# A change to a kernel

A Trainium2 kernel in raw Bass. Each change is traced through the code before it is run; then its result is given, and at the end why.

## The inputs

From the reference program:

~~~python
D_MODEL = 1024
BATCH = 1
SEQ = 256
DEPTH = 4
DEC_BATCH = 8
DEC_SEQ = 8
PAST_LEN = 1024
PAGE_SIZE = 128
N_MIXERS = 4
NL_CONV = (DEPTH + 3) // 4
NL_SWA = (DEPTH + 2) // 4
NL_POOL = (DEPTH + 1) // 4
NL_MLA = DEPTH // 4
D_FF = 4 * D_MODEL
CONV_WIDTH = 3
SWA_GROUPS = ((128, 1), (512, 4), (2048, 16))
N_SWA_GROUPS = 3
SWA_HEADS = 8
SWA_HEAD_DIM = 64
SWA_WIDTH = SWA_HEADS * SWA_HEAD_DIM
SWA_BLK = 128
SWA_SCALE = SWA_HEAD_DIM ** -0.5
POOL_WINDOWS = (2, 4, 8, 16)
POOL_GROUP = D_MODEL // 4
POOL_HIST = 15
MLA_HEADS = 8
Q_LORA = 384
KV_LORA = 256
QK_NOPE = 128
QK_ROPE = 64
V_DIM = 128
MLA_BLK = 128
MLA_SCALE = (QK_NOPE + QK_ROPE) ** -0.5
ROPE_BASE = 10000.0
EPS = 1e-6
NEG = -1e30
kernel_name = 'hybrid_conv_dilswa_pool_mla_adaln_step'
~~~

The reference program's inputs, by name, type and shape:

~~~text
x_prompt: float32 [1, 256, 1024]
x_sample: float32 [8, 8, 1024]
state_conv: float32 [1, 8, 2, 1024]
state_swa0: float32 [1, 8, 128, 2, 8, 64]
state_swa1: float32 [1, 8, 512, 2, 8, 64]
state_swa2: float32 [1, 8, 1024, 2, 8, 64]
state_pool: float32 [1, 8, 15, 1024]
cache_mla: float32 [1, 80, 128, 320]
page_table: int32 [8, 8]
c_prompt: float32 [1, 1024]
c_sample: float32 [8, 1024]
ada_w: float32 [4, 1024, 6144]
ada_b: float32 [4, 6144]
norm1_g: float32 [4, 1024]
norm2_g: float32 [4, 1024]
mlp_w1: float32 [4, 1024, 4096]
mlp_w2: float32 [4, 4096, 1024]
conv_w_in: float32 [1, 1024, 3072]
conv_k: float32 [1, 3, 1024]
conv_w_out: float32 [1, 1024, 1024]
swa_w_qkv: float32 [1, 1024, 4608]
swa_qn_g: float32 [1, 3, 64]
swa_kn_g: float32 [1, 3, 64]
swa_w_o: float32 [1, 512, 1024]
pool_w: float32 [1, 4, 256, 256]
pool_scale: float32 [1, 1024]
mla_w_qa: float32 [1, 1024, 384]
mla_g_qa: float32 [1, 384]
mla_w_qb: float32 [1, 384, 1536]
mla_w_kva: float32 [1, 1024, 320]
mla_g_kva: float32 [1, 256]
mla_w_kvb: float32 [1, 256, 2048]
mla_g_qn: float32 [1, 128]
mla_g_kn: float32 [1, 128]
mla_g_qr: float32 [1, 64]
mla_g_kr: float32 [1, 64]
mla_w_o: float32 [1, 1024, 1024]
~~~

## The kernel

This version passes the check below. Parts that the changes do not touch are left out, as marked.

~~~python
from contextlib import ExitStack
import numpy as np
# ... lines 3 to 8 stand in the diff
AX_X = mybir.AxisListType.X
P = 128
D = 1024
KD = D // P
TP = 256
NS, SS = 8, 8
TS = NS * SS
T = TP + TS
# ... lines 17 to 30 left out
LORA, ROPE, NOPE, VD, QL = 256, 64, 128, 128, 384
# ... lines 32 to 35 left out
RING = 4
SLOT = 2048
NCH = {"ada": [0] * 96}
for _l, _m in enumerate(({"conv_in": [2] * 12, "conv_out": [2] * 4},
# ... lines 40 to 42 left out
    NCH.update(_m)
    NCH[f"mlp1_{_l}"] = [2] * 16
    NCH[f"mlp2_{_l}"] = [0, 0, 0, 2] * 4
    if _l == 3:
        _out, _m1, _m2 = NCH.pop("mla_out"), NCH.pop("mlp1_3"), NCH.pop("mlp2_3")
        NCH.update({"mla_v": "resident", "mla_k": "resident", "mla_out": _out, "mlp1_3": _m1, "mlp2_3": _m2})
RESIDENT = {"mla_v": 4, "mla_k": 8}
UNIT0, CHUNK0, EARLY0 = {}, {}, {}
_u = _c = _e = 0
for _name, _k in NCH.items():
    UNIT0[_name], CHUNK0[_name], EARLY0[_name] = _u, _c, _e
# ... lines 54 to 59 left out
for _name, _k in (("ident", P), ("ones", P), ("halves", P), ("swa_prompt", 2 * G * TP), ("swa_old", OLD_BLOCKS * SS),
                  ("swa_new", NS * G * SS), ("mla_new", NS * SS), ("causal", P), ("cos", T), ("sin", T), ("rot", ROPE),
                  ("pool_rc", 4 * 16), ("eps", 1)):
    TAB[_name] = slice(_n, _n + _k)
# ... lines 64 to 72 left out
def tables():
# ... lines 74 to 80 left out
    for b in range(2):
        for g, (w, r) in enumerate(SWA):
# ... lines 83 to 95 left out
    for n in range(NS):
        for k in range(SS):
            for q in range(k, SS):
                lat[n * SS + k, n, q] = 0.0
                for g, (w, r) in enumerate(SWA):
# ... lines 101 to 105 left out
    half = ROPE // 2
    inv = (np.float32(10000.0) ** (-np.arange(half, dtype=np.float32) / np.float32(half))).astype(np.float32)
# ... lines 108 to 112 left out
    for i in range(half):
        rot[half + i, i] = -1.0
        rot[i, half + i] = 1.0
    t[:ROPE, TAB["rot"]] = rot
    for g, w in enumerate(POOL_W):
# ... lines 118 to 121 left out
        self.eng, self.sem, self.base, self.k = eng, sem, 0, 0
# ... lines 123 to 128 left out
    def enter(self, i, per):
        self.base0, self.per = self.base + self.k, per
        self.base, self.k = self.base0 + i * per, 0
    def leave(self, rounds):
        assert self.k == self.per, (self.k, self.per)
        self.base, self.k = self.base0 + rounds * self.per, 0
def build(nc, A, O):
# ... lines 136 to 141 stand in the diff
                sems[name] = ctx.enter_context(nc.semaphore(name))
# ... lines 143 to 159 stand in the diff
            n = int(np.prod(shape))
            a = taken[0] if at is None else at
            if at is None:
                taken[0] += n
            assert a + n <= WORK, (a, n)
            names = "abcd"[:len(shape)]
            return work[:, a:a + n].rearrange(f"p ({' '.join(names)}) -> p {' '.join(names)}",
                                              **dict(zip(names, shape)))
        x_in, vec_in, c_in = area(3, D), area(3, P), area(D)
        cv_in, cv_b, cv_c, cv_v = area(D), area(KD, T), area(KD, T), area(KD, T)
        cv_p = area(KD, 2 + TP)
# ... lines 171 to 177 stand in the diff
        sw_k, sw_v = area(12, T), area(3, G * SWA_W)
        both = taken[0]
        sw_sq, sw_s, sw_pT, sw_m = area(4, T), area(2, G * TP), area(2, 6, P), area(2, 4)
        taken[0] = both
        sd_q = area(12, NS, 2, SS)
        sd_K = [area(OLD_BLOCKS, SWA_W), area(OLD_BLOCKS, SWA_W, at=0)]
        sd_V, sd_KT = area(OLD_BLOCKS, SWA_W), area(2, OLD_BLOCKS * P)
        sd_S, sd_P, sd_m = area(S_BLOCKS, 64), area(S_BLOCKS, 64), area(5, 64)
        sw_o = hT[:, 0:4, :]
        taken[0] = 0
        pl_p, pl_s = area(KD, HIST + TP), area(KD, NS, HIST + SS)
# ... lines 189 to 195 stand in the diff
        ml_lat, ml_rope, ml_tok, ml_qa = area(2, T), area(T), area(3, LAT), area(3, T)
        ml_sq, ml_rot = area(4, T), area(2, T)
        both = taken[0]
        ml_V, ml_k, ml_s = area(2, H, VD), area(H, TP), area(2, TP)
        ml_pT, ml_m = area(2, 2, P), area(2, 4)
        taken[0] = both
        md_q, md_qr = area(2, NS, H, SS), area(NS, H, SS)
        md_pg = [area(PAGES, LAT), area(PAGES, LAT, at=0)]
        md_lT, md_rT = area(2, PAGES, PAGE), area(PAGES, PAGE)
        md_sq, md_ss = area(H * NOPE), area(PAGES + 1, H)
        md_S, md_P, md_m = area(PAGES + 1, 64), area(PAGES + 1, 64), area(5, 64)
        md_o = area(2, H, TS)
        assert taken[0] <= WORK - 4096
        ml_o = hT
        y_out = area(3, D, at=10240)
# ... lines 211 to 217 left out
        bank = [ctx.enter_context(nc.psum_tensor(f"bank{i}", [P, 512], F32)) for i in range(8)]
        landed = [sem(f"weights_landed{i}") for i in range(RING)]
        acc_free = [sem(f"acc_free{i}") for i in range(4)]
        VEC_DMAS = 16
        stores = [0]
        def store(eng, dst, src):
            eng.dma_start(dst, src).then_inc(sem("stored"), 16)
            stores[0] += 1
        def wait_chunk(eng, phase, u, c):
            n = NCH[phase]
            if phase in RESIDENT:
                eng.wait_ge(sem("early_chunk_done"), EARLY0[phase] + c + 1)
            elif c == n[u] - 1:
                eng.wait_ge(sem("unit_done"), UNIT0[phase] + u + 1)
            else:
                eng.wait_ge(sem("early_chunk_done"), EARLY0[phase] + sum(x - 1 for x in n[:u] if x) + c + 1)
        def chunk_no(phase, u, c):
            return CHUNK0[phase] + c + (0 if phase in RESIDENT else sum(NCH[phase][:u]))
        def wait_read(eng, a):
            eng.wait_ge(acc_free[a % 4], a // 4 + 1)
        def wait_bank(eng, a):
            if a >= 4:
                eng.wait_ge(acc_free[a % 4], a // 4)
        def wait_banks(eng, phase):
            for a in range(CHUNK0[phase], CHUNK0[phase] + 4):
                wait_bank(eng, a)
        def mod_base(l, kind):
            return l * 48 + kind * 8
        block = ctx.enter_context(nc.Block())
        @block.sync
        def _(sp):
            sp.dma_start(x_in[:, 0:2, :], A["x_prompt"].rearrange("a (t p) d -> p (a t) d", p=P)).then_inc(sem("x_landed"), 16)
            sp.dma_start(x_in[0:TS, 2, :], A["x_sample"].rearrange("n s d -> (n s) d")).then_inc(sem("x_landed"), 16)
            def load(unit, slot, kc, cols, src, first=False):
                if not first:
                    sp.wait_ge(sem("unit_done"), unit - RING + 1)
                sp.dma_start(ring[:, slot, 0:kc * cols].rearrange("p (k c) -> p k c", k=kc), src)\
                  .then_inc(landed[slot], 16)
            ada = A["ada_w"].rearrange("l (k p) n -> l p k n", p=P)
            for u in range(24):
                load(u, u % RING, KD, 256, ada[0, :, :, u * 256:(u + 1) * 256], first=u < RING)
            with sp.Fori(1, DEPTH) as l:
                for u in range(24):
                    load(l * 24 + u, u % RING, KD, 256,
                         ada[bass.ds(l, 1), :, :, u * 256:(u + 1) * 256].rearrange("l p k n -> (l p) k n"))
            def plain(phase, w, n, kc=KD, cols=256, col0=0):
                v = w.rearrange("(k p) n -> p k n", p=P)
                for u in range(n):
                    U = UNIT0[phase] + u
                    c = col0 + u * cols
                    width = min(cols, v.shape[2] - c)
                    load(U, U % RING, kc, width, v[:, :, c:c + width])
            def mlp(l):
                b1, b2 = UNIT0[f"mlp1_{l}"], UNIT0[f"mlp2_{l}"]
# ... lines 272 to 288 left out
            def windows(n, kv, dst, done):
                def old(g):
                    return A[f"state_swa{g}"][0, bass.ds(n, 1)][:, :, kv]
                sp.dma_start(dst[:, 0, :], old(0).rearrange("n p h d -> (n p) (h d)")).then_inc(done, 16)
                sp.dma_start(dst[:, 1:5, :], old(1).rearrange("n (b p) h d -> (n p) b (h d)", p=P)).then_inc(done, 16)
                last = old(2).rearrange("n (b j r) h d -> (n b) j r (h d)", j=16, r=16)
                for b in range(4):
                    sp.dma_start(dst[:, 5 + b, :], last[b, :, 0:8, :]).then_inc(done, 16)
# ... lines 297 to 299 left out
            with sp.Fori(0, NS // 2 - 1) as i:
                for half in range(2):
                    n = 2 * i + half
                    sp.wait_ge(sem("swd_keys_turned"), 12 * n + 12)
                    windows(n + 2, 0, sd_K[half], sem(f"swa_K_landed{half}"))
# ... lines 305 to 309 left out
            U = UNIT0["pool"]
# ... lines 311 to 318 left out
            def pages(n, half):
                for j in range(PAGES):
                    phys = sp.value_load(pages_sb[0:1, bass.ds(n * PAGES + j, 1)], min_val=0, max_val=N_PHYS - 1)
                    sp.dma_start(md_pg[half][:, j, :], A["cache_mla"][0, bass.ds(phys, 1)].rearrange("a p e -> (a p) e"))\
                      .then_inc(sem(f"pages_landed{half}"), 16)
            pages(0, 0)
            pages(1, 1)
            with sp.Fori(1, NS // 2) as i:
                for half in range(2):
                    sp.wait_ge(sem("md_pv"), 2 * i + half - 1)
# ... lines 329 to 341 left out
        def _(gp):
            gp.memset(vec_in[0:64, 2, :], 0.0).then_inc(sem("vec_cleared"), 1)
            U = UNIT0["mlp1_0"]
            with gp.Fori(0, NS) as n:
                gp.wait_ge(sem("unit_done"), U + 4 * n)
                for g in range(G):
                    rows = SWA_KEEP[g]
                    lost = SWA_KEEP[g] + SS - O[f"swa{g}_s"].shape[2]
                    gp.dma_start(O[f"swa{g}_s"][0, bass.ds(n, 1), 0:rows - lost].rearrange("n l k h d -> (n l) (k h d)"),
                                 A[f"state_swa{g}"][0, bass.ds(n, 1), lost:rows].rearrange("n l k h d -> (n l) (k h d)"))\
                      .then_inc(sem("stored"), 16)
            stores[0] += G * NS
            store(gp, O["pool_s"][0, :, 0:HIST - SS], A["state_pool"][0, :, SS:HIST])
            gp.wait_ge(sem("conv_state_out"), 2)
            gp.dma_start(O["conv_p"].rearrange("a b r d -> (a b r) d"), cv_out[0:2, :]).then_inc(sem("conv_rows_stored"), 16)
            gp.dma_start(O["conv_s"].rearrange("a n r d -> (a n r) d"), cv_out[2:18, :]).then_inc(sem("conv_rows_stored"), 16)
            wait_banks(gp, "swa_out")
            for g in range(G):
                v = sw_v[:, :, g * SWA_W:(g + 1) * SWA_W]
                for t in range(2):
                    if g or t:
                        r0 = t * P if g else 0
                        gp.dma_start(O[f"swa{g}_p"][0, 0, r0:r0 + P, 1].rearrange("p h d -> p (h d)"), v[:, t, :])\
                          .then_inc(sem("values_stored"), 16)
                r0 = O[f"swa{g}_s"].shape[2] - SS
                gp.dma_start(O[f"swa{g}_s"][0, :, r0:r0 + SS, 1].rearrange("n s h d -> n s (h d)"), v[0:TS, 2, :])\
                  .then_inc(sem("values_stored"), 16)
            for i, (g, t) in enumerate(KEY_TILES):
                gp.wait_ge(sem("key_tile_copied"), i + 1)
                if t < 2:
                    r0 = t * P if g else 0
                    dst, rows = O[f"swa{g}_p"][0, 0, r0:r0 + P, 0].rearrange("p h d -> p (h d)"), P
                else:
                    r0 = O[f"swa{g}_s"].shape[2] - SS
                    dst, rows = O[f"swa{g}_s"][0, :, r0:r0 + SS, 0].rearrange("n s h d -> n s (h d)"), TS
                gp.dma_start(dst, sw_kt[0:rows, i % 2, :]).then_inc(sem(f"key_tile_stored{i % 2}"), 16)
            gp.wait_ge(sem("pool_state_out"), 4)
            gp.dma_start(O["pool_p"].rearrange("a b r d -> (a b r) d"), pl_out[P - HIST:P, 0, :]).then_inc(sem("pool_rows_stored"), 16)
            gp.dma_start(O["pool_s"][0, :, HIST - SS:HIST], pl_out[0:TS, 1, :]).then_inc(sem("pool_rows_stored"), 16)
            gp.wait_ge(sem("latent_tok"), 3)
            gp.dma_start(O["mla_p"].rearrange("a b (t p) e -> p (a b t) e", p=P), ml_tok[:, 0:2, :]).then_inc(sem("latent_rows_stored"), 16)
            gp.dma_start(O["mla_s"].rearrange("a n s e -> (a n s) e"), ml_tok[0:TS, 2, :]).then_inc(sem("latent_rows_stored"), 16)
            gp.wait_ge(sem("y_copied"), 6)
            store(gp, O["y_prompt"].rearrange("a (t p) d -> p (a t) d", p=P), y_out[:, 0:2, :])
            store(gp, O["y_sample"].rearrange("n s d -> (n s) d"), y_out[0:TS, 2, :])
            gp.wait_ge(sem("stored"), 16 * stores[0])
            for i in range(2):
                gp.wait_ge(sem(f"key_tile_stored{i}"), 16 * (len(KEY_TILES) // 2))
            gp.wait_ge(sem("values_stored"), 16 * len(KEY_TILES))
            for name in ("conv", "pool", "latent"):
                gp.wait_ge(sem(f"{name}_rows_stored"), 32)
        @block.scalar
        def _(act):
# ... lines 395 to 406 left out
            def vec_rows(row, n, src, col=0):
                act.dma_start(vec_in[row - 256:row - 256 + n, 2, col:col + src.shape[-1]], src).then_inc(vecs, 16)
# ... lines 409 to 418 left out
            vec_rows(VEC_GKR, 1, A["mla_g_kr"])
            act.wait_ge(sem("start_turned"), 1)
            act.activation(c_tmp[:, 0, :], bank[5][:, 0:KD * (1 + NS)], ACT.Exp, scale=-1.0).then_inc(sem("exp_c"), 1)
            with act.Fori(0, 12) as i:
                for p in range(2):
                    for b in range(2):
# ... lines 425 to 431 stand in the diff
                    act.activation(hT[:, k:k + 2, :], xT[:, k:k + 2, :], ACT.Square).then_inc(sem("squares"), 1)
                act.wait_ge(sem("norm_sum"), ni + 1)
                act.activation(rstd[:, 0, :], bank[4][:, 0:T], ACT.Sqrt, bias=tb("eps"), scale=1.0 / D).then_inc(sem("norm_std"), 1)
                for k in range(KD):
                    act.wait_ge(sem("normed"), KD * ni + k + 1)
# ... lines 437 to 442 stand in the diff
                act.activation(dst, bank[a % 4][0:m, 0:n], ACT.Copy).then_inc(acc_free[a % 4], 1)
            def rms(name, phase, chunks, items, sq, n=T):
                def root(i):
                    idx, m, width = items[i]
                    act.wait_ge(sem(f"{name}_summed"), i + 1)
                    if i >= 2:
# ... lines 449 to 452 left out
                for i, (u, c, m, dst) in enumerate(chunks):
# ... lines 454 to 461 left out
                    act.activation(dst, bank[a % 4][0:m, 0:n], ACT.Copy).then_inc(acc_free[a % 4], 1)
                for i in range(roots, len(items)):
                    root(i)
            def prompt_attention(name, s, pT, m, scale, blocks):
                for j in range(17):
# ... lines 467 to 471 left out
                    if j >= 1:
# ... lines 473 to 477 left out
                        flat = pT[:, i % 2, :, :].rearrange("p b q -> p (b q)")
                        w0 = min(nb, 4) * P
                        if nb > 4:
                            act.activation(flat[:, w0:nb * P], bank[5][:, 0:nb * P - w0], ACT.Copy)
                        act.activation(flat[:, 0:w0], bank[4][:, 0:w0], ACT.Copy).then_inc(sem(f"{name}_pT"), 1)
            def decode_exp(name, n, s, p, scale):
# ... lines 484 to 501 stand in the diff
                    k = 2 * u + c
                    copy_chunk("conv_in", u, c, (cv_b if k < KD else cv_c)[:, k % KD, :])
            act.wait_ge(sem("conv_state_turned"), 1)
            for i in range(2):
                act.activation(cv_out[0:18, i * 512:(i + 1) * 512], bank[6 + i][0:18, :], ACT.Copy)\
                   .then_inc(sem("conv_state_out"), 1)
            mlp(0)
            norm(2)
# ... lines 510 to 515 left out
            for i, (g, t) in enumerate(KEY_TILES):
# ... lines 517 to 520 left out
                act.activation(sw_kt[0:rows, i % 2, :], bank[6 + i % 2][0:rows, :], ACT.Copy).then_inc(sem("key_tile_copied"), 1)
            prompt_attention("swp", sw_s, sw_pT, sw_m, SWA_SCALE, lambda b: G * (b + 1))
            def swa_keys(n, between=None):
                for c in range(4):
                    if c >= 2 or not isinstance(n, int) or n > 0:
                        act.wait_ge(sem("swd_scored"), 4 * n + c - 1)
                    for i, (b0, nb) in enumerate(((0, 4), (4, 4), (8, 1))):
                        act.wait_ge(sem("swd_keys_turned"), 12 * n + 3 * c + i + 1)
                        act.activation(sd_KT[:, c % 2, b0 * P:(b0 + nb) * P], bank[4 + i][:, 0:nb * P], ACT.Copy)\
# ... lines 530 to 533 left out
            with act.Fori(0, NS - 1) as n:
# ... lines 535 to 538 left out
            act.dma_start(pl_in[0:NS * HIST, :], A["state_pool"].rearrange("a n r d -> (a n r) d")).then_inc(sem("pool_state_landed"), 16)
            act.dma_start(ml_kvb.rearrange("p k h e -> p k (h e)"), A["mla_w_kvb"][0].rearrange("(k p) n -> p k n", p=P))\
               .then_inc(sem("kvb_landed"), 16)
            norm(4)
            for i in range(4):
                act.wait_ge(sem("pool_state_turned"), i + 1)
                rows = P if i < 2 else TS
                act.activation(pl_out[0:rows, i // 2, (i % 2) * 512:(i % 2 + 1) * 512], bank[i][0:rows, :], ACT.Copy)\
# ... lines 547 to 549 left out
            norm(6)
# ... lines 551 to 555 left out
            for t in range(3):
                rows = P if t < 2 else TS
                act.wait_ge(sem("latent_turned"), t + 1)
                act.activation(ml_tok[0:rows, t, :], bank[4 + t % 2][0:rows, 0:LAT], ACT.Copy).then_inc(sem("latent_tok"), 1)
            for i in range(4):
# ... lines 561 to 563 left out
                act.activation(ml_V[:, t, 4 * q:4 * q + 4, :], bank[a % 4][:, :].rearrange("p (h d) -> p h d", h=4), ACT.Copy)\
                   .then_inc(acc_free[a % 4], 1)
            act.wait_ge(sem("qb_norm_done"), 16)
            rms("mk_norm", "mla_k", k_chunks, k_items, ml_sq, TP)
            for h in range(H):
                act.wait_ge(sem("wk_turned"), h + 1)
                act.activation(ml_wkT[:, h, :], bank[6 + h % 2][:, 0:LORA], ACT.Copy).then_inc(sem("wk_copied"), 1)
            prompt_attention("mlp", ml_s, ml_pT, ml_m, MLA_SCALE, lambda b: b + 1)
            def page_squares(k, first=False, j=0):
                act.wait_ge(sem("md_keys"), k + 2 if not first else 1)
                if not first:
                    act.wait_ge(sem("md_reduced"), k + 1)
                rows, b0 = (TS, 2) if first else (P, 2 * (j % 2))
                act.activation(md_sq[0:rows, 0:512], bank[b0][0:rows, :], ACT.Square)
                act.activation(md_sq[0:rows, 512:1024], bank[b0 + 1][0:rows, :], ACT.Square).then_inc(sem("md_squared"), 1)
            def mla_pages(n, between=None):
                for j in range(PAGES + 1):
                    if j < PAGES:
                        act.wait_ge(sem("md_turned"), PAGES * n + j + 1)
                        act.activation(md_lT[:, :, j, :], bank[6][:, 0:2 * P].rearrange("p (c k) -> p c k", c=2), ACT.Copy)
                        act.activation(md_rT[0:ROPE, j, :], bank[6][0:ROPE, 2 * P:3 * P], ACT.Copy).then_inc(sem("md_latents"), 1)
# ... lines 585 to 591 left out
            page_squares(0, first=True)
# ... lines 593 to 596 left out
            with act.Fori(0, NS - 1) as n:
# ... lines 598 to 601 left out
            for i in range(6):
# ... lines 603 to 605 left out
                act.activation(y_out[0:rows, t, (i % 2) * 512:(i % 2 + 1) * 512], bank[i][0:rows, :], ACT.Copy)\
                   .then_inc(sem("y_copied"), 1)
        @block.tensor
        def _(pe):
            def slot(s, kc, cols):
                return ring[:, s, 0:kc * cols].rearrange("p (k c) -> p k c", k=kc)
            def weights(u, more=0):
                pe.wait_ge(landed[u % RING], 16 * (u // RING + 1) + 16 * more)
            def turn(dst, src, m):
                return pe.transpose(dst, src, ident[0:m, 0:m])
            def unit(phase, u, kc, cols, chunks, rhs, n=T):
                U = UNIT0[phase] + u
                weights(U)
                w = slot(U % RING, kc, cols)
                for c, (col, m, ks) in enumerate(chunks):
                    a = chunk_no(phase, u, c)
                    wait_bank(pe, a)
                    for i, k in enumerate(ks):
                        mm = pe.matmul(bank[a % 4][0:m, 0:n], w[:, k, col:col + m], rhs(k),
                                       start=i == 0, stop=i == len(ks) - 1)
                    mm.then_inc(sem("unit_done" if c == len(chunks) - 1 else "early_chunk_done"), 1)
            def pairs(phase, n_units, kc, rhs, each=None):
                for u in range(n_units):
                    unit(phase, u, kc, 256, [(c * P, P, range(kc)) for c in range(2)], rhs)
                    if each:
# ... lines 631 to 644 stand in the diff
                pe.wait_ge(sem(f"{name}_squared"), idx[-1] + 1)
                if i >= 2:
                    pe.wait_ge(sem(f"{name}_read"), i - 1)
                for x in idx:
                    mm = pe.matmul(bank[4 + i % 2][0:m, 0:n], what, sq[0:m, x % 4, 0:n], start=x == idx[0], stop=x == idx[-1])
                mm.then_inc(sem(f"{name}_summed"), 1)
# ... lines 651 to 681 stand in the diff
            pe.wait_ge(sem("tables_landed"), 32)
            pe.wait_ge(sem("c_landed"), 48)
            for k in range(KD):
                mm = turn(bank[5][:, k * 9:(k + 1) * 9], c_in[0:1 + NS, k * P:(k + 1) * P], 1 + NS)
            mm.then_inc(sem("start_turned"), 1)
            for k in range(KD):
                mm = turn(bank[6][:, k * 16:(k + 1) * 16], cv_in[0:2 * NS, k * P:(k + 1) * P], 2 * NS)
            mm.then_inc(sem("start_turned"), 1)
            pe.wait_ge(sem("vecs_landed"), 16 * VEC_DMAS)
            for t, m in enumerate((P, P, 64)):
# ... lines 692 to 694 left out
            for k in range(KD):
                if k >= 4:
                    pe.wait_ge(sem("x_copied"), k - 3)
                for t, m in enumerate((P, P, TS)):
# ... lines 699 to 702 left out
            pe.wait_ge(sem("x_ready"), 1)
            def ada_products(p, u0, i=0):
                for q in range(4):
                    weights(u0 + q, 2 * i)
                    w = slot((u0 + q) % RING, KD, 256)
# ... lines 708 to 710 left out
                    mm.then_inc(sem("unit_done"), 1)
# ... lines 712 to 719 left out
            with pe.Fori(0, 11) as i:
# ... lines 721 to 728 left out
            norm(0)
# ... lines 730 to 733 left out
            for k in range(KD):
                mm = turn(bank[6 + k // 4][0:18, (k % 4) * P:(k % 4 + 1) * P], cv_st[:, k, :], P)
            mm.then_inc(sem("conv_state_turned"), 1)
            mlp(0)
            norm(2)
# ... lines 739 to 743 left out
            for u in range(6):
                U = UNIT0["swa_v"] + u
                weights(U)
                w = slot(U % RING, KD, 256)
                for t, m in enumerate((P, P, TS)):
                    a = chunk_no("swa_v", u, t)
                    wait_bank(pe, a)
                    for k in range(KD):
                        mm = pe.matmul(bank[a % 4][0:m, 0:256], hT[:, k, t * P:t * P + m], w[:, k, :],
                                       start=k == 0, stop=k == KD - 1)
                    mm.then_inc(sem("unit_done" if t == 2 else "early_chunk_done"), 1)
# ... lines 755 to 785 left out
            def swa_scores(hd, b):
                o = 64 * (hd % 2)
                n = (b + 1) * P
                for g in range(G):
                    j = 4 * g + hd // 2
                    dst = bank[2 * b + (g // 2 if b else 0)]
# ... lines 792 to 854 left out
            def decode(name, m, ready, values, load_sem, per):
                def fetched(half, rounds):
                    pe.wait_ge(sem(f"{load_sem}{half}"), per * rounds)
# ... lines 858 to 905 left out
            for u in range(4):
                U = UNIT0["mla_qb"] + u
                weights(U)
                w = slot(U % RING, 3, 384)
                for c, (col, m) in enumerate(((0, NOPE), (NOPE, ROPE), (192, NOPE), (192 + NOPE, ROPE))):
# ... lines 911 to 914 left out
                    mm.then_inc(sem("unit_done" if c == 3 else "early_chunk_done"), 1)
# ... lines 916 to 939 left out
            for i in range(4):
# ... lines 941 to 946 left out
                mm.then_inc(sem("early_chunk_done"), 1)
            pe.wait_ge(sem("latent_tok"), 3)
            for hd in range(H + 1):
                if hd < H:
# ... lines 951 to 954 left out
                    mm.then_inc(sem("early_chunk_done"), 1)
# ... lines 956 to 993 left out
            def mla_turn_and_score(n, half):
                def q():
                    return [md_q[:, c, bass.ds(n, 1), :, :].rearrange("p a h s -> p (a h s)") for c in range(2)]
                qr = md_qr[0:ROPE, bass.ds(n, 1), :, :].rearrange("p a h s -> p (a h s)")
                dyn = not isinstance(n, int) or n > 0
                for j in range(PAGES + 1):
                    k = PAGES * n + j
                    if j < PAGES:
# ... lines 1002 to 1005 left out
                        for c in range(2):
                            turn(bank[6][:, c * P:(c + 1) * P], md_pg[half][:, j, c * P:(c + 1) * P], P)
                        turn(bank[6][0:ROPE, 2 * P:3 * P], md_pg[half][:, j, 2 * P:LAT], P).then_inc(sem("md_turned"), 1)
# ... lines 1009 to 1025 left out
                pe.matmul(bank[6][0:TS, 448:512], ml_rope[:, TP:T], md_qr[:, bass.ds(n, 1), :, :].rearrange("p a h s -> p (a h s)"),
                          start=True, stop=True).then_inc(sem("md_scored"), 1)
            def mla_decode_values(n, half):
# ... lines 1029 to 1031 left out
                for c in range(2):
                    for b in range(PAGES + 1):
                        v, p = ((md_pg[half][:, b, c * P:(c + 1) * P], md_P[:, b, :]) if b < PAGES
# ... lines 1035 to 1048 left out
            pe.wait_ge(sem("x_ready"), 9)
            for i in range(6):
                t = i // 2
                m = P if t < 2 else TS
                for k in range(4):
                    mm = turn(bank[i][0:m, k * P:(k + 1) * P], xT[:, 4 * (i % 2) + k, t * P:t * P + m], P)
                mm.then_inc(sem("y_turned"), 1)
        @block.vector
        def _(dve):
# ... lines 1058 to 1064 stand in the diff
                own.link(dve.reciprocal(rstd[:, 0, :], rstd[:, 0, :]))
                for k in range(KD):
                    dve.tensor_tensor(hT[:, k, :], xT[:, k, :], rstd[:, 0, :], ALU.mult).then_inc(sem("normed"), 1)
                dve.wait_ge(sem("normed"), KD * (ni + 1))
                hs = hT[:, :, TP:T].rearrange("p k (n s) -> p k n s", s=SS)
                def cols(base):
# ... lines 1071 to 1076 stand in the diff
                dve.tensor_tensor(seq(stmp[:, par, :]), seq(y[:, TP:T]), gate_s.unsqueeze(2).to_broadcast([P, NS, SS]), ALU.mult)\
                   .then_inc(acc_free[a % 4], 1)
                dve.wait_ge(acc_free[a % 4], freed)
                ins = dve.tensor_tensor(x[:, TP:T], x[:, TP:T], stmp[:, par, :], ALU.add)
                if last:
                    ins.then_inc(sem("x_ready"), 1)
            def mixer_update(phase, l):
                g = mod_base(l, 2)
                for k in range(KD):
                    u, c = (0, k) if phase == "pool" else (k // 2, k % 2)
                    a = chunk_no(phase, u, c)
# ... lines 1088 to 1119 stand in the diff
                    r = rstd[0:m, i % 2, 0:n]
                    dve.wait_ge(sem(f"{name}_read"), i + 1)
                    own.link(dve.reciprocal(r, r))
                    for x, g in zip(idx, gains):
                        u, c, _, dst = chunks[x]
                        wait_read(dve, chunk_no(phase, u, c))
                        if g is None:
                            ins = dve.tensor_tensor(dst, dst, r, ALU.mult)
                        else:
                            ins = dve.scalar_tensor_tensor(dst, dst, g, r, ALU.mult, ALU.mult)
                    ins.then_inc(sem(f"{name}_done"), 1)
            dve.wait_ge(sem("exp_c"), 1)
            own.link(dve.tensor_scalar(c_tmp[:, 1, :], c_tmp[:, 0, :], 1.0, None, ALU.add))
            own.link(dve.reciprocal(c_tmp[:, 1, :], c_tmp[:, 1, :]))
            dve.tensor_tensor(silu_c[:, :, :].rearrange("p k c -> p (k c)"),
                              bank[5][:, 0:KD * 9], c_tmp[:, 1, :], ALU.mult).then_inc(sem("silu_ready"), 1)
# ... lines 1136 to 1141 left out
            own.mark(dve.tensor_tensor(qk_gain[:, :], vcol(VEC_GQN), vcol(VEC_GKN), ALU.mult))
            for k in range(KD):
                dve.wait_ge(sem("x_turned"), k + 1)
                dve.tensor_copy(xT[:, k, :], bank[k % 4][:, 0:T]).then_inc(sem("x_copied" if k < KD - 1 else "x_ready"), 1)
            with dve.Fori(0, 12) as i:
                for p in range(2):
                    dve.wait_ge(sem("ada_turned"), 2 * i + p + 1)
                    dve.tensor_tensor(mod[:, bass.ds(16 * i + 8 * p, 8), :],
                                      bank[4 + p][:, 0:72].rearrange("p (k c) -> p k c", c=1 + NS),
                                      vec_flat[:, bass.ds(16 * i + 8 * p, 8)].unsqueeze(2).to_broadcast([P, KD, 1 + NS]), ALU.add)\
                       .then_inc(sem("ada_read"), 1)
            dve.wait_ge(sem("ada_read"), 26)
            for l in range(DEPTH):
                for w in range(2):
                    s = mod[:, mod_base(l, 3 * w + 1):mod_base(l, 3 * w + 1) + KD, :]
                    g = vcols((VEC_N2 if w else VEC_N1) + l * KD, KD).unsqueeze(2).to_broadcast([P, KD, 1 + NS])
                    own.mark(dve.scalar_tensor_tensor(s, s, 1.0, g, ALU.add, ALU.mult))
            g = mod[:, mod_base(2, 2):mod_base(2, 2) + KD, :]
            own.link(dve.tensor_tensor(g, g, vcols(VEC_POOL, KD).unsqueeze(2).to_broadcast([P, KD, 1 + NS]), ALU.mult))
            norm(0)
            for k in range(KD):
# ... lines 1163 to 1165 left out
                dve.tensor_tensor(cv_p[:, k, 2:], cv_c[:, k, 0:TP], bank[a % 4][:, 0:TP], ALU.mult)
                dve.tensor_tensor(cv_s[:, k, :, 2:], seq(cv_c[:, k, TP:T]), seq(bank[a % 4][:, TP:T]), ALU.mult)\
                   .then_inc(acc_free[a % 4], 1)
                wait_read(dve, a)
                vp, vs = cv_v[:, k, 0:TP], seq(cv_v[:, k, TP:T])
                for r in range(3):
                    kc = vcol(VEC_CONV + r * KD + k)
                    up, us = cv_p[:, k, r:r + TP], cv_s[:, k, :, r:r + SS]
                    if r == 0:
                        own.mark(dve.tensor_scalar(vp, up, kc, None, ALU.mult))
                        own.link(dve.tensor_scalar(vs, us, kc, None, ALU.mult))
                    else:
                        own.mark(dve.scalar_tensor_tensor(vp, up, kc, vp, ALU.mult, ALU.add))
                        own.link(dve.scalar_tensor_tensor(vs, us, kc, vs, ALU.mult, ALU.add))
                dve.tensor_tensor(cv_b[:, k, :], cv_b[:, k, :], cv_v[:, k, :], ALU.mult).then_inc(sem("conv_mixed"), 1)
            dve.tensor_copy(cv_st[:, :, 0:2], cv_p[:, :, TP:TP + 2])
            dve.tensor_copy(cv_st[:, :, 2:18].rearrange("p k (n r) -> p k n r", r=2), cv_s[:, :, :, SS:SS + 2])\
# ... lines 1183 to 1185 left out
            norm(2)
            rms("swa_norm", "swa_qk", qk_chunks,
                qk_items, lambda j: [vcol((VEC_QN if j < 12 else VEC_KN) + j % 12 // 4)])
            def prompt_attention(name, s, m, scale, blocks, add, out):
                for j in range(18):
                    if j < 16:
# ... lines 1192 to 1198 left out
                        dve.tensor_scalar(m[:, j % 2, 1:2], m[:, j % 2, 0:1], -scale, None, ALU.mult).then_inc(sem(f"{name}_max"), 1)
# ... lines 1200 to 1229 left out
            dve.tensor_copy(c_tmp[0:1, 0, 0:1], c_tmp[0:1, 0, 1:2]).then_inc(sem("swa_prompt_done"), 1)
# ... lines 1231 to 1249 left out
            def subtract(name, n, s, m, blocks):
                dve.wait_ge(sem(f"{name}_max_turned"), n + 1)
                own.link(dve.tensor_reduce(m[0:64, 1, 0:1], bank[7][0:64, 128:256], AX_X, ALU.max))
                dve.tensor_scalar(m[0:64, 2, :], ident[0:64, 0:64], m[0:64, 1, 0:1], None, ALU.mult).then_inc(sem(f"{name}_diag"), 1)
# ... lines 1254 to 1256 left out
            def swa_result(n):
                dve.wait_ge(sem("swd_pv"), n + 1)
                own.link(dve.reciprocal(sd_m[:, 3, :], bank[7][:, 320:384]))
                for x in range(2):
                    r = slice(64 * x, 64 * x + 64)
                    def half(ap):
# ... lines 1263 to 1284 left out
            dve.wait_ge(sem("h_prompt"), KD * 5)
            dve.wait_ge(sem("h_sample"), 5)
# ... lines 1287 to 1289 left out
            for g, w in enumerate(POOL_W):
# ... lines 1291 to 1293 left out
                while reach < w:
                    dp, ds_ = (pl_a, pl_sa) if reach in (1, 4) else (pl_b, pl_sb)
                    lo = 2 * reach - 1
# ... lines 1297 to 1305 left out
                dve.tensor_tensor(pl_d[:, k, 0:16], pl_d[:, k, 0:16], hT[:, k, 0:16], ALU.subtract).then_inc(sem("pooled"), 1)
# ... lines 1307 to 1349 left out
            dve.tensor_copy(c_tmp[0:1, 0, 0:1], c_tmp[0:1, 0, 1:2]).then_inc(sem("mla_prompt_done"), 1)
# ... lines 1351 to 1399 left out
def kernel(**inputs):
# ... lines 1401 to 1407 left out
    O = {name: nc.dram_tensor(f"out_{name}", shape, F32, kind="ExternalOutput").ap() for name, shape in OUTPUTS}
# ... lines 1409 to 1411 left out
~~~

## The check

Each version is built for the chip and then run in the instruction-level simulator with its race detector on. The run must end, and the outputs must be finite and agree with the reference within bounds. A version can fail by a data race, a semaphore race, a deadlock, NaN or inf, wrong values, a read of memory that it has not written, or a refusal by the build. The simulator fills memory that was never written with NaN and refuses most reads of bytes that still belong to an earlier tile.

## Change 1, to the kernel above

~~~diff
--- before.py
+++ after.py
@@ -3,6 +3,7 @@
 import concourse.bass as bass
 from concourse import mybir
 F32 = mybir.dt.float32
+F32R = mybir.dt.float32r
 I32 = mybir.dt.int32
 ALU = mybir.AluOpType
 ACT = mybir.ActivationFunctionType
@@ -136,6 +137,10 @@
     with ExitStack() as ctx:
         def sb(name, shape, dt=F32):
             return ctx.enter_context(nc.sbuf_tensor(name, shape, dt))
+        def aligned(place):
+            return place + -place % 32
+        def over(name, shape, place):
+            return nc.alloc_sbuf_tensor_at(name, shape, F32R, offset=place)
         sems = {}
         def sem(name):
             if name not in sems:
@@ -143,17 +148,21 @@
             return sems[name]
         tab = sb("tab", [P, TAB_W])
         xT = sb("xT", [P, KD, T])
+        place_h = aligned(nc.sbuf_base)
         hT = sb("hT", [P, KD, T])
         mod = sb("mod", [P, DEPTH * 48, 1 + NS])
         vec = sb("vec", [P, 3, P])
         silu_c = sb("silu_c", [P, KD, 1 + NS])
         c_tmp = sb("c_tmp", [P, 2, KD * (1 + NS)])
         qk_gain = sb("qk_gain", [P, 1])
+        place_ring = aligned(nc.sbuf_base)
         ring = sb("ring", [P, RING, SLOT])
+        ring_hi = sb("ring_hi", [P, 2, SLOT], F32R)
         rstd = sb("rstd", [P, 2, T])
         stmp = sb("stmp", [P, 2, TS])
         pages_sb = sb("pages_sb", [1, NS * PAGES], I32)
         WORK = 29200
+        place_work = aligned(nc.sbuf_base)
         work = sb("work", [P, WORK])
         taken = [0]
         def area(*shape, at=None):
@@ -171,7 +180,13 @@
         cv_s = area(KD, NS, 2 + SS)
         cv_st, cv_out = area(KD, 2 + 2 * NS), area(D)
         ada_rows = area(2, D, at=20000)
+        HIDDEN = 4 * KD * T
         hidden = area(4 * KD, T, at=0)
+        hidden_lo = over("hidden_lo", [P, 4 * KD, T], place_work)
+        hidden_hi = over("hidden_hi", [P, 4 * KD, T], place_work + 4 * HIDDEN)
+        h_hi = over("h_hi", [P, KD, T], place_work + 8 * HIDDEN)
+        h_lo = over("h_lo", [P, KD, T], place_h)
+        ring_lo = over("ring_lo", [P, RING, SLOT], place_ring)
         taken[0] = 0
         sw_q = area(12, T)
         sw_kt = area(2, SWA_W)
@@ -189,7 +204,7 @@
         pl_a, pl_b = area(2, HIST + TP), area(2, HIST + TP)
         pl_sa, pl_sb = area(2, NS, HIST + SS), area(2, NS, HIST + SS)
         pl_d, pl_out = area(KD, T), area(2, D)
-        pl_in = area(D, at=20000)
+        pl_in = area(D, at=2 * HIDDEN)
         taken[0] = 0
         ml_kvb = area(2, H, NOPE + VD, at=WORK - 4096)
         ml_qn, ml_wkT, ml_qp = area(H, T), area(H, LORA), area(H, T)
@@ -425,7 +440,7 @@
                         act.wait_ge(sem("unit_done"), 8 * i + 4 * p + 2 * b + 2)
                         act.activation(ada_rows[0:1 + NS, p, b * 512:(b + 1) * 512], bank[2 * p + b][0:1 + NS, :], ACT.Copy)\
                            .then_inc(sem("ada_copied"), 1)
-            def norm(ni):
+            def norm(ni, split=False):
                 l, w = ni // 2, ni % 2
                 act.wait_ge(sem("x_ready"), ni + 1)
                 for k in range(0, KD, 2):
@@ -437,6 +452,11 @@
                     act.activation(hT[:, k, 0:TP], hT[:, k, 0:TP], ACT.Identity,
                                    bias=mod[:, mod_base(l, 3 * w) + k, 0:1],
                                    scale=mod[:, mod_base(l, 3 * w + 1) + k, 0:1]).then_inc(sem("h_prompt"), 1)
+                if split:
+                    act.wait_ge(sem("h_prompt"), KD * (ni + 1))
+                    act.wait_ge(sem("h_sample"), ni + 1)
+                    for k in range(0, KD, 2):
+                        act.activation(h_hi[:, k:k + 2, :], hT[:, k:k + 2, :], ACT.Copy).then_inc(sem("h_hi"), 1)
             def copy_chunk(phase, u, c, dst, m=P, n=T):
                 a = chunk_no(phase, u, c)
                 wait_chunk(act, phase, u, c)
@@ -484,18 +504,34 @@
                 act.wait_ge(sem(f"{name}_sub"), n + 1)
                 act.activation(p, s, ACT.Exp, scale=scale).then_inc(sem(f"{name}_exp"), 1)
             def mlp(l):
-                norm(2 * l + 1)
                 b1, a1, e1 = UNIT0[f"mlp1_{l}"], CHUNK0[f"mlp1_{l}"], EARLY0[f"mlp1_{l}"]
+                def weights_hi(u, i=0):
+                    act.wait_ge(landed[(b1 + u) % RING], 16 * ((b1 + u) // RING + 1) + 16 * i)
+                    act.wait_ge(sem("unit_done"), b1 + u - 1 + 4 * i)
+                    for half in range(2):
+                        words = slice(half * SLOT // 2, (half + 1) * SLOT // 2)
+                        act.activation(ring_hi[:, u % 2, words], ring[:, (b1 + u) % RING, words], ACT.Copy)\
+                           .then_inc(sem("weights_hi"), 1)
+                weights_hi(0)
+                weights_hi(1)
+                norm(2 * l + 1, split=True)
                 with act.Fori(0, 4) as i:
                     for u in range(4):
                         for c in range(2):
                             a = a1 + 2 * u + c
+                            x = 8 * i + 2 * u + c
                             if c == 0:
                                 act.wait_ge(sem("early_chunk_done"), e1 + 4 * i + u + 1)
                             else:
                                 act.wait_ge(sem("unit_done"), b1 + 4 * i + u + 1)
-                            dst = hidden[:, bass.ds(8 * i + 2 * u + c, 1), :].rearrange("p a t -> p (a t)")
-                            act.activation(dst, bank[a % 4][:, 0:T], ACT.Relu).then_inc(acc_free[a % 4], 1)
+                            raw, hi = (y[:, bass.ds(x, 1), :].rearrange("p a t -> p (a t)") for y in (hidden, hidden_hi))
+                            act.activation(raw, bank[a % 4][:, 0:T], ACT.Relu).then_inc(acc_free[a % 4], 1)
+                            if c == 1:
+                                weights_hi(u + 2, i)
+                            act.wait_ge(sem("hidden_squared"), 32 * l + x + 1)
+                            act.activation(hi, raw, ACT.Copy).then_inc(sem("hidden_hi"), 1)
+                for u in range(18, 32):
+                    weights_hi(u)
             norm(0)
             for u in range(8):
                 for c in range(2):
@@ -631,14 +667,15 @@
                         each(u)
             def h(k):
                 return hT[:, k, :]
-            def norm(ni):
+            def norm(ni, split=False):
                 for k in range(KD):
                     if k % 2 == 0:
                         pe.wait_ge(sem("squares"), KD // 2 * ni + k // 2 + 1)
                     mm = pe.matmul(bank[4][:, 0:T], ones, hT[:, k, :], start=k == 0, stop=k == KD - 1)
                 mm.then_inc(sem("norm_sum"), 1)
-                pe.wait_ge(sem("h_sample"), ni + 1)
-                pe.wait_ge(sem("h_prompt"), KD * (ni + 1))
+                if not split:
+                    pe.wait_ge(sem("h_sample"), ni + 1)
+                    pe.wait_ge(sem("h_prompt"), KD * (ni + 1))
             def sum_squares(name, items, i, sq, n=T):
                 idx, m, width = items[i]
                 what = halves if (m, width) == (P, SWA_HD) else ones[0:m, 0:m]
@@ -651,31 +688,40 @@
             def mlp(l):
                 b1, b2 = UNIT0[f"mlp1_{l}"], UNIT0[f"mlp2_{l}"]
                 a1, a2 = CHUNK0[f"mlp1_{l}"], CHUNK0[f"mlp2_{l}"]
-                norm(2 * l + 1)
+                norm(2 * l + 1, split=True)
+                def products(a, U, u, c, x_hi, x_lo, i=0, first=True, last=True, ready=None):
+                    w_hi, w_lo = (y.rearrange("p (k c) -> p k c", k=KD)[:, :, c * P:(c + 1) * P]
+                                  for y in (ring_hi[:, u % 2, :], ring_lo[:, U % RING, :]))
+                    for k in range(KD):
+                        if c == 0 and k % 4 == 0:
+                            pe.wait_ge(sem("weights_split"), 64 * l + 2 * u + k // 4 + 1 + 8 * i)
+                        if ready:
+                            ready(k)
+                        for j, (w, x) in enumerate(((w_hi, x_hi), (w_hi, x_lo), (w_lo, x_hi))):
+                            mm = pe.matmul(bank[a % 4][:, 0:T], w[:, k, :], x(k), start=first and k == 0 and j == 0,
+                                           stop=last and k == KD - 1 and j == 2)
+                    return mm
+                def h_ready(k):
+                    if k % 2 == 0:
+                        pe.wait_ge(sem("h_split"), 4 * l + k // 2 + 1)
                 with pe.Fori(0, 4) as i:
                     for u in range(4):
-                        weights(b1 + u, i)
-                        w = slot((b1 + u) % RING, KD, 256)
                         for c in range(2):
                             a = a1 + 2 * u + c
                             pe.wait_ge(acc_free[a % 4], a // 4 + 2 * i)
-                            for k in range(KD):
-                                mm = pe.matmul(bank[a % 4][:, 0:T], w[:, k, c * P:(c + 1) * P], hT[:, k, :],
-                                               start=k == 0, stop=k == KD - 1)
-                            mm.then_inc(sem("unit_done" if c else "early_chunk_done"), 1)
-                pe.wait_ge(sem("hidden_ready"), 32 * (l + 1))
+                            products(a, b1 + u, u, c, lambda k: h_hi[:, k, :], lambda k: h_lo[:, k, :], i,
+                                     ready=h_ready if u == c == 0 else None)\
+                                .then_inc(sem("unit_done" if c else "early_chunk_done"), 1)
                 with pe.Fori(0, 2) as i:
                     for half in range(2):
                         for q in range(4):
-                            weights(b2 + 4 * half + q, 2 * i)
-                            w = slot((b2 + q) % RING, KD, 256)
+                            pe.wait_ge(sem("hidden_ready"), 32 * l + KD * (q + 1))
                             for c in range(2):
                                 a = a2 + 2 * half + c
                                 if q == 0:
                                     pe.wait_ge(acc_free[a % 4], a // 4 + i)
-                                for k in range(KD):
-                                    mm = pe.matmul(bank[a % 4][:, 0:T], w[:, k, c * P:(c + 1) * P], hidden[:, q * KD + k, :],
-                                                   start=q == 0 and k == 0, stop=q == 3 and k == KD - 1)
+                                mm = products(a, b2 + 4 * half + q, 16 + 4 * half + q, c, lambda k: hidden_hi[:, q * KD + k, :],
+                                              lambda k: hidden_lo[:, q * KD + k, :], 2 * i, first=q == 0, last=q == 3)
                                 if q == 3 and c == 0:
                                     mm.then_inc(sem("early_chunk_done"), 1)
                             mm.then_inc(sem("unit_done"), 1)
@@ -1058,7 +1104,7 @@
             own = Steps(dve, sem("vector_steps"))
             def seq(ap):
                 return ap.rearrange("p (n s) -> p n s", s=SS)
-            def norm(ni):
+            def norm(ni, split=False):
                 l, w = ni // 2, ni % 2
                 shift, scale = mod_base(l, 3 * w), mod_base(l, 3 * w + 1)
                 dve.wait_ge(sem("norm_std"), ni + 1)
@@ -1071,6 +1117,11 @@
                     return mod[:, base:base + KD, 1:1 + NS].unsqueeze(3).to_broadcast([P, KD, NS, SS])
                 own.link(dve.tensor_tensor(hs, hs, cols(scale), ALU.mult))
                 dve.tensor_tensor(hs, hs, cols(shift), ALU.add).then_inc(sem("h_sample"), 1)
+                if split:
+                    for k in range(0, KD, 2):
+                        dve.wait_ge(sem("h_hi"), KD // 2 * l + k // 2 + 1)
+                        dve.tensor_tensor(h_lo[:, k:k + 2, :], hT[:, k:k + 2, :], h_hi[:, k:k + 2, :], ALU.subtract)\
+                           .then_inc(sem("h_split"), 1)
             def update(a, x, gate_p, gate_s, par, freed, last):
                 y = bank[a % 4]
                 dve.scalar_tensor_tensor(x[:, 0:TP], y[:, 0:TP], gate_p, x[:, 0:TP], ALU.mult, ALU.add)
@@ -1088,32 +1139,39 @@
                     wait_chunk(dve, phase, u, c)
                     update(a, xT[:, k, :], mod[:, g + k, 0:1], mod[:, g + k, 1:1 + NS], k % 2, a // 4 + 1, k == KD - 1)
             def mlp(l):
-                norm(2 * l + 1)
-                b1, b2 = UNIT0[f"mlp1_{l}"], UNIT0[f"mlp2_{l}"]
-                a1, a2 = CHUNK0[f"mlp1_{l}"], CHUNK0[f"mlp2_{l}"]
-                e1, e2 = EARLY0[f"mlp1_{l}"], EARLY0[f"mlp2_{l}"]
-                g = mod_base(l, 5)
+                b1, a1, a2 = UNIT0[f"mlp1_{l}"], CHUNK0[f"mlp1_{l}"], CHUNK0[f"mlp2_{l}"]
+                def weights_lo(u, i=0):
+                    for half in range(2):
+                        words = slice(half * SLOT // 2, (half + 1) * SLOT // 2)
+                        dve.wait_ge(sem("weights_hi"), 64 * l + 2 * u + half + 1 + 8 * i)
+                        s = (b1 + u) % RING
+                        dve.tensor_tensor(ring_lo[:, s, words], ring[:, s, words], ring_hi[:, u % 2, words], ALU.subtract)\
+                           .then_inc(sem("weights_split"), 1)
+                weights_lo(0)
+                weights_lo(1)
+                norm(2 * l + 1, split=True)
                 with dve.Fori(0, 4) as i:
                     for u in range(4):
                         for c in range(2):
                             a = a1 + 2 * u + c
+                            x = 8 * i + 2 * u + c
+                            raw, hi, lo = (y[:, bass.ds(x, 1), :].rearrange("p a t -> p (a t)")
+                                           for y in (hidden, hidden_hi, hidden_lo))
                             dve.wait_ge(acc_free[a % 4], a // 4 + 1 + 2 * i)
-                            dst = hidden[:, bass.ds(8 * i + 2 * u + c, 1), :].rearrange("p a t -> p (a t)")
-                            dve.tensor_tensor(dst, dst, dst, ALU.mult).then_inc(sem("hidden_ready"), 1)
-                with dve.Fori(0, 2) as i:
-                    for half in range(2):
+                            dve.tensor_tensor(raw, raw, raw, ALU.mult).then_inc(sem("hidden_squared"), 1)
+                            if c == 1:
+                                weights_lo(u + 2, i)
+                            dve.wait_ge(sem("hidden_hi"), 32 * l + x + 1)
+                            dve.tensor_tensor(lo, raw, hi, ALU.subtract).then_inc(sem("hidden_ready"), 1)
+                g = mod_base(l, 5)
+                for u in range(16):
+                    if u + 18 < 32:
+                        weights_lo(u + 18)
+                    if u % 4 == 3:
                         for c in range(2):
-                            a = a2 + 2 * half + c
-                            if c == 0:
-                                dve.wait_ge(sem("early_chunk_done"), e2 + 2 * i + half + 1)
-                            else:
-                                dve.wait_ge(sem("unit_done"), b2 + 8 * i + 4 * half + 4)
-                            k = 4 * i + 2 * half + c
-                            x = xT[:, bass.ds(k, 1), :].rearrange("p a t -> p (a t)")
-                            gp = mod[:, bass.ds(k + g, 1), 0:1].rearrange("p a t -> p (a t)")
-                            gs = mod[:, bass.ds(k + g, 1), 1:1 + NS].rearrange("p a t -> p (a t)")
-                            update(a, x, gp, gs, c, a // 4 + 1 + i, False)
-                dve.tensor_copy(c_tmp[0:1, 0, 0:1], c_tmp[0:1, 0, 1:2]).then_inc(sem("x_ready"), 1)
+                            k = u // 2 - 1 + c
+                            wait_chunk(dve, f"mlp2_{l}", u, c)
+                            update(a2 + k, xT[:, k, :], mod[:, g + k, 0:1], mod[:, g + k, 1:1 + NS], c, (a2 + k) // 4 + 1, k == KD - 1)
             def rms(name, phase, chunks, items, gains_of, n=T):
                 for i, (idx, m, _) in enumerate(items):
                     gains = gains_of(i)
~~~

### Trace

1. Hunks in order.
 - F32R and `aligned`/`over` are added, giving float32r tensors at chosen SBUF bytes.
 - `place_h`, `place_ring` and `place_work` are taken. `ring_hi` [P,2,2048] is new.
 - `hidden_lo` lies over `hidden`, `hidden_hi` at work word 10240, `h_hi` at 20480, `h_lo` over `hT`, and `ring_lo` over `ring`. `pl_in` moves from 20000 to 20480.
 - Scalar: `norm(split)` writes `h_hi`. `mlp` adds `weights_hi` copies and `hidden_hi` copies.
 - Tensor: the mlp uses three float32r products per k in the acc banks, gated by `weights_split`, `h_split` and `hidden_ready`.
 - Vector: it writes `h_lo`, `ring_lo` and `hidden_lo`, and the mlp2 update loop is unrolled.

2. Space. `tab`: 384+1536+72+192+64+128+640+64+64+1 = 3145 words = 12580 B, with 9 old blocks. `xT` and `hT` take 20480, `mod` 6912, `vec` 1536, `silu_c` 288, `c_tmp` 576 and `qk_gain` 4. `ring` takes 32768, `ring_hi` 16384, `rstd` 2560, `stmp` 512, `pages_sb` 256 and `work` 116800. The sum is 211656 B, plus small padding. The Trainium skill's SBUF page gives about 208 KiB usable, 212992 B. The slack is about 1.3 KB. Lines 211 to 217 are left out and could hold another tensor, so some risk of refusal remains, but the printed tensors fit.

3. Weight counts. `weights_hi` adds 2 per unit over 32 units, so 64 per layer. For unit 0 scalar waits `unit_done >= b1-1`. For unit 2 it waits b1+1, meaning unit 0 is finished and `ring_hi[0]` is free. In the loop at i=3, u=3, the call is `weights_hi(5, 3)`, which is unit 17. The tail covers 18 to 31. Each half holds 1024 words, k 0..3 or 4..7, and tensor waits `64*l+2*u+k//4+1+8*i`. For mlp2 the last trip is i=1, half=1, q=3: u=23 with 2*i gives 46+16=62, plus 1 or 2, so 63 or 64. That matches unit 31.

4. Can `ring_lo` hit a load in flight? The vector subtract follows `weights_hi`, whose copy waited on `landed`. The next load of the slot waits `unit_done >= unit - RING + 1`, and that unit's matmuls themselves wait on `weights_split`. The in-place write is ordered on both sides.

5. Deadlock in mlp1, unit 0? Scalar: Relu c=0, wait squared, copy hi, then Relu c=1, `weights_hi(2)`, wait squared. Vector: square c=1, `weights_lo(2)`, wait `hidden_hi`. Neither waits for a later act of the other. Unit 1's weights were split before the loop. In the tail, vector's `weights_lo(18+u)` for u=3 is unit 21, needing unit 19 done. Tensor needs only splits up to 19 for that, so it proceeds.

6. Activations. The `h_hi` semaphore gains 4 per mlp, and vector waits `4*l + k//2 + 1`. `h_split` is the same on tensor. `raw` is squared by vector. Its later read by the same engine comes after `hidden_hi >= 32*l+x+1`, which follows `hidden_squared`, so the same-engine read has a semaphore path. `hidden_ready` at q=3 is 32*l+32. These close.

7. Update loop: `wait_chunk(dve, ..., u=3, c=0)` asks for early count EARLY0+1, and c=1 asks for UNIT0+4. At u=15, k=6 and 7. `x_ready` comes from the last update, k=7, still one per mlp. Consistent with the old total.

8. Who owned the bytes that `hidden_hi` now takes? Work words in layer 0: `x_in` 0..3072, `vec_in` ..3456, `c_in` ..4480, `cv_in` ..5504, `cv_b` ..8064, `cv_c` ..10624, `cv_v` ..13184, `cv_p` (8*258) ..15248, `cv_s` (640) ..15888, `cv_st` (144) ..16032, `cv_out` 16032..17056. The old `hidden` stopped at 10240. The new `hidden_hi` is 10240..20480 and covers `cv_out`: (16032-10240)/320 = 18.1 and (17056-10240)/320 = 21.3, so x = 18 to 21.

9. Is `cv_out` stored before x=18? Scalar writes it, increments `conv_state_out` twice, and goes straight to `mlp(0)` with no wait on `conv_rows_stored`. The store is on gpsimd, after `with gp.Fori(0, NS) as n: gp.wait_ge(sem("unit_done"), U + 4 * n)` with U = UNIT0["mlp1_0"]. At n=7 the wait is U+28. Only afterwards come `gp.wait_ge(sem("conv_state_out"), 2)` and the two DMAs from `cv_out[0:2]` and `cv_out[2:18]`.

10. Unit count U+28 means sixteen mlp1 units and twelve mlp2 units are done. Tensor at q=2 of the first mlp2 group waits `hidden_ready >= 24`, which requires the `hidden_hi` copies of x=18..21. So the overwrite happens on every schedule before the store is issued. Could a hidden wait in vector's left-out lines 1183 to 1185 save it? A wait there for the store would block the mlp, while the store needs the mlp's units, so it could only hang. The passing code had no conflict because x ended at word 10240.

11. Is this reported as a race? Copies x=18..21 reach gpsimd through `hidden_hi`, vector's `hidden_ready`, tensor's `unit_done` and gpsimd's wait. The write and the DMA's read are ordered. The DMA reads initialised, finite bytes: rounded squared activations in partitions 0..17. `out_conv_p` and `out_conv_s` then receive hidden values instead of the conv state rows.

12. Remaining overlaps. `pl_in` at 20480 lies on `h_hi`. Scalar's last `weights_hi(31)` waits `unit_done >= b1+30`, after all mlp1 reads of `h_hi`, and `mlp(1)`'s exact place is in left-out lines. `ml_tok` (8128..9088) lay within the old `hidden`. `sw_v` (8704..13312) was partly inside, so its store already needed ordering, in left-out lines. `y_out` at 10240 is written after `y_turned`, later than the mlp's reads.

13. The certain fault is the clobbered `cv_out`: ordered, finite and wrong in both conv state outputs. Less likely alternatives are a space refusal from the slim margin, or a race in the left-out store waits. The forecast is wrong values.

Verdict before the run: it gives wrong values (chance of passing: 4 in 100).

### Result

The version read memory that it had not written, or went out of bounds.

~~~text
RuntimeError: Attempt to read data for sbuf tensor work (id: 19) accessed memory that's potentially conflicting with
  - hidden_hi_50 (line 143, 
~~~

## Trying a fix

Steps 8 to 10 found it. The refused read of `work` fits gpsimd's store of `cv_out`, whose words 16032 to 17056 `hidden_hi` has taken; the message is cut before naming the reader. The store must precede the mlp's unit waits, and scalar must wait for it.

~~~diff
--- before.py
+++ after.py
@@ -357,4 +357,7 @@
         def _(gp):
             gp.memset(vec_in[0:64, 2, :], 0.0).then_inc(sem("vec_cleared"), 1)
+            gp.wait_ge(sem("conv_state_out"), 2)
+            gp.dma_start(O["conv_p"].rearrange("a b r d -> (a b r) d"), cv_out[0:2, :]).then_inc(sem("conv_rows_stored"), 16)
+            gp.dma_start(O["conv_s"].rearrange("a n r d -> (a n r) d"), cv_out[2:18, :]).then_inc(sem("conv_rows_stored"), 16)
             U = UNIT0["mlp1_0"]
             with gp.Fori(0, NS) as n:
@@ -368,7 +371,4 @@
             stores[0] += G * NS
             store(gp, O["pool_s"][0, :, 0:HIST - SS], A["state_pool"][0, :, SS:HIST])
-            gp.wait_ge(sem("conv_state_out"), 2)
-            gp.dma_start(O["conv_p"].rearrange("a b r d -> (a b r) d"), cv_out[0:2, :]).then_inc(sem("conv_rows_stored"), 16)
-            gp.dma_start(O["conv_s"].rearrange("a n r d -> (a n r) d"), cv_out[2:18, :]).then_inc(sem("conv_rows_stored"), 16)
             wait_banks(gp, "swa_out")
             for g in range(G):
@@ -542,4 +542,5 @@
                 act.activation(cv_out[0:18, i * 512:(i + 1) * 512], bank[6 + i][0:18, :], ACT.Copy)\
                    .then_inc(sem("conv_state_out"), 1)
+            act.wait_ge(sem("conv_rows_stored"), 32)
             mlp(0)
             norm(2)
~~~

Gpsimd now needs only `conv_state_out` before both stores, so scalar's wait for 32 cannot close a cycle. Both reads of `cv_out` finish before any `hidden_hi` copy. Counts and space are unchanged. The remaining risk lies in later layers: `hidden_hi` also covers part of `sw_v`, whose store waits are likely in left-out lines, and numerical bounds after layer 0 are still untested. Passing is more likely than not. Chance of passing: 73 in 100.

The patched version passed the check.

The run confirms that the early store and scalar's wait together remove the refusal; neither was run alone, and the patched version was not run on a chip. The patch cures the fault. "The store must precede the mlp's unit waits" holds only while `cv_out` keeps its words. Given up is a start of `mlp(0)` on scalar that waits for no store: its first weight copies, and so the first weight splits, now follow both DMAs, though only the `hidden_hi` copies need that order. The guess about `sw_v` waits met no failure.

## Why change 1 failed

The rule that decides the case comes from the stated check: most reads of bytes that still belong to an earlier tile are refused, here a read through `work` of bytes last written as the separate tensor `hidden_hi`. Before the change `hidden` ended at word 10240, below `cv_out`, so the late store was harmless. By the code's order a chip would store hidden values as conv state (not run), so a chip is harmed too.

The trace in hindsight. Steps 8 to 10 reached the right bytes, order and DMA. Step 11 went wrong: "The DMA reads initialised, finite bytes", so it expected the outputs to "receive hidden values". It assumed that ordered and initialised bytes can be read under any name. `hidden_hi` is a separate tensor made by `nc.alloc_sbuf_tensor_at`, while `cv_out` is a view of `work`; both were in the printed lines, so the refusal comes at the DMA's read, before any output is compared. Step 13 carried the error into the forecast. It also listed a space refusal and a race as alternatives; neither was reported. The patched version keeps the same tensors, so the space doubt closes for it.

To carry over. When a change lays a new, separately named tensor over an arena, list every arena view in that range that is read after the new tensor's write without being written again in between, such as the source of a delayed store. In the check, most such reads through the old name fail as another tensor's bytes, before any wrong values are compared.
